# Two-layer encoder with attention, Fourier mixing, cross-attention and gated convolution feed-forward

A Trainium2 kernel in Tile, and a series of changes to it. Each change is traced through the code, then its result is given.

The kernel keeps 256 tokens feature-major in `X` and runs two layers: a mixer of attention and a Fourier branch joined by gates, a cross-attention over `mem`, and a gated feed-forward with a three-tap convolution. Weights are loaded by DMA into `w32` tiles, and `split` turns each into a rounded `hi` (ScalarE) and a remainder `lo` (VectorE), so that three float32r products stand for one float32 product. Results gather in PSUM and are evacuated by ScalarE and VectorE, many through `tmp1` and `tmp2` tiles, while `Sums` builds the sums of squares for the norms over `D`. The generators `ko_as`, `ko_ws` and `memory_key` lay the next projection's work between the steps of `post_pre`. Tile derives all semaphores from the reads and writes, and a tag's slot passes on when every access of the earlier tile is done.

## The inputs

The reference program's inputs, by name, type and shape:

~~~text
x: float32 [1, 256, 2048]
mem: float32 [1, 256, 2048]
mix_pre_g: float32 [2, 2048]
w_in: float32 [2, 2048, 4096]
q_norm_g: float32 [2, 128]
k_norm_g: float32 [2, 128]
w_attn_o: float32 [2, 2048, 2048]
w_four_o: float32 [2, 1024, 2048]
w_gate: float32 [2, 2048, 4096]
b_gate: float32 [2, 4096]
w_mix_o: float32 [2, 2048, 2048]
mix_post_g: float32 [2, 2048]
xa_pre_g: float32 [2, 2048]
mem_norm_g: float32 [2, 2048]
w_xq: float32 [2, 2048, 512]
w_xkv: float32 [2, 2048, 1024]
w_xo: float32 [2, 512, 2048]
xa_post_g: float32 [2, 2048]
ffn_pre_g: float32 [2, 2048]
w_up: float32 [2, 2048, 11264]
conv_w: float32 [2, 3, 11264]
conv_b: float32 [2, 11264]
w_down: float32 [2, 5632, 2048]
ffn_post_g: float32 [2, 2048]
~~~

## The kernel

This version passes the check below.

~~~python
from contextlib import ExitStack
import numpy as np
import concourse.bass as bass
import concourse.tile as tile
from concourse import mybir
from concourse._compat import with_exitstack
F32 = mybir.dt.float32
F32R = mybir.dt.float32r
AF = mybir.ActivationFunctionType
ALU = mybir.AluOpType
AX = mybir.AxisListType
PSUM = bass.MemoryType.PSUM
P = 128
D = 2048
T = 256
L = 2
KT = D // P
NH = 16
NKV = 4
GRP = NH // NKV
DFF = 5632
NQ = 4
QK = DFF // P // NQ
EPS = 1e-6
UW = 2048
HW = 1024
O_MIXPRE, O_MIXPOST, O_XAPRE, O_MEMG, O_XAPOST, O_FFNPRE, O_FFNPOST = range(0, 112, 16)
O_BG, O_CW0, O_CW1, O_CW2, O_CB, O_QG, O_KG, NPAR = 112, 144, 232, 320, 408, 496, 497, 498
C_ID, C_COS, C_SIN, NCON = 0, 128, 384, 640
C_T1, C_CC, C_SC, NDFT = 0, 512, 1024, 1536
@with_exitstack
def encoder(ctx: ExitStack, tc: tile.TileContext, t, out):
    nc = tc.nc
    def pool(name, bufs=1, **kw):
        return ctx.enter_context(tc.tile_pool(name=name, bufs=bufs, **kw))
    cp = pool("const")
    big = pool("big")
    wp = pool("weights", 2)
    t1 = pool("tmp1", 5)
    t2 = pool("tmp2", 5)
    sm = pool("small", 4)
    ps_mm = pool("ps_mm", 4, space=PSUM)
    ps_sc = pool("ps_sc", 2, space=PSUM)
    ps_pt = pool("ps_pt", 1, space=PSUM)
    ps_pv = pool("ps_pv", 1, space=PSUM)
    ones = cp.tile([P, P], F32, tag="ones", name="ones")
    nc.vector.memset(ones, 1.0)
    eps_t = cp.tile([P, 1], F32, tag="eps", name="eps_t")
    nc.vector.memset(eps_t, EPS)
    zero_t = cp.tile([P, 2], F32, tag="zero", name="zero_t")
    nc.vector.memset(zero_t, 0.0)
    con = cp.tile([P, NCON], F32, tag="con", name="con")
    ident = con[:, C_ID : C_ID + P]
    cos_t = con[:, C_COS : C_COS + T]
    sin_t = con[:, C_SIN : C_SIN + T]
    mk = cp.tile([P, 2, T], F32, tag="mk", name="mk")
    pars = [cp.tile([P, NPAR], F32, tag=f"par{l}", name=f"par{l}") for l in range(L)]
    X = big.tile([P, KT, T], F32, tag="X", name="X")
    def load_x(k, n):
        nc.sync.dma_start(X[:, k : k + n], t["x"][:, k * T : (k + n) * T].rearrange("p (k n) -> p k n", k=n))
    def tmp1(name, dt=F32):
        return t1.tile([P, T], dt, tag="t1", name=name)
    def tmp2(name, dt=F32):
        return t2.tile([P, 2, T], dt, tag="t2", name=name)
    def psum(name):
        return ps_mm.tile([P, 512], F32, tag="mm", name=name)
    def psum_pv(name):
        return ps_pv.tile([P, 512], F32, tag="pv", name=name)
    def psum_pt(name):
        return ps_pt.tile([P, 512], F32, tag="pt", name=name)
    def load(src, n=HW):
        w = wp.tile([P, HW], F32, tag="w32", name="w32", bufs=5)
        nc.sync.dma_start(w[:, :n], src)
        return w
    class Unit:
        def __init__(self, src, n=UW):
            self.cuts = [(c, min(HW, n - c)) for c in range(0, n, HW)]
            self.loaded = [load(src[:, c : c + m], m) for c, m in self.cuts]
            self.parts = []
        def split(self, pieces=2):
            i = len(self.parts)
            for (_, m), w in list(zip(self.cuts, self.loaded))[i : i + pieces]:
                hi = wp.tile([P, HW], F32R, tag="whi", name="whi", bufs=4)
                nc.scalar.copy(hi[:, :m], w[:, :m])
                lo = wp.tile([P, HW], F32R, tag="wlo", name="wlo", bufs=3)
                nc.vector.tensor_sub(lo[:, :m], w[:, :m], hi[:, :m].bitcast(F32))
                self.parts.append((hi, lo))
        def __call__(self, col, width=P):
            hi, lo = self.parts[col // HW]
            c = col % HW
            return hi[:, c : c + width], lo[:, c : c + width]
    def unit(src, n=UW):
        w = Unit(src, n)
        w.split()
        return w
    def block(ps, w, col, a, first, last):
        hi, lo = w(col)
        nc.tensor.matmul(ps, hi, a, start=first, stop=False, skip_group_check=True)
        nc.tensor.matmul(ps[:, :T], lo, a[:, 0:T], start=False, stop=last, skip_group_check=True)
    def block_merged(ps, w, col, a, first, last):
        hi, lo = w(col)
        for i, (x, y) in enumerate(((hi, a[:, :T]), (hi, a[:, T:]), (lo, a[:, :T]))):
            nc.tensor.matmul(ps[:, :T], x, y, start=first and i == 0, stop=last and i == 2)
    def flat(a, kt):
        return a[:, kt].rearrange("p s n -> p (s n)")
    def ws_chunk(src, A, nkt, name="ws", blk=block, between=None):
        w = unit(src, nkt * P)
        ps = psum(name)
        for k in range(nkt):
            blk(ps, w, k * P, flat(A, k), k == 0, k == nkt - 1)
            if k == 8 and between is not None:
                between()
        return ps
    def ko_ws(src, A, dst):
        w = Unit(src[0])
        w.split(1)
        yield
        w.split()
        yield
        pss = [psum(f"ko{j}") for j in range(4)]
        for g in range(4):
            ahead = unit(src[g + 1]) if g < 3 else None
            yield
            for k in range(4):
                kt = 4 * g + k
                for j in range(4):
                    block_merged(pss[j], w, k * 512 + j * P, flat(A, kt), kt == 0, kt == KT - 1)
            w = ahead
            if g == 3:
                for j in range(4):
                    nc.scalar.copy(dst[j], pss[j][:, :T])
            yield
    def ko_as(src, A, pss, w0=None):
        w = w0 or Unit(src[0])
        w.split(1)
        yield
        w.split()
        yield
        pss += [psum(f"as{j}") for j in range(2)]
        for g in range(4):
            ahead = unit(src[g + 1]) if g < 3 else None
            yield
            for k in range(4):
                kt = 4 * g + k
                hi, lo = w(k * 512, 512)
                for j in range(2):
                    ah = A[:, kt, 0, j * P : (j + 1) * P]
                    al = A[:, kt, 1, j * P : (j + 1) * P]
                    nc.tensor.matmul(pss[j], ah, hi, start=kt == 0, stop=False)
                    nc.tensor.matmul(pss[j], ah, lo, start=False, stop=False)
                    nc.tensor.matmul(pss[j], al, hi, start=False, stop=kt == KT - 1)
            w = ahead
            yield
    def run(gen):
        for _ in gen:
            pass
    def merge(ps, dst):
        b = tmp1("half")
        nc.scalar.copy(b, ps[:, T : 2 * T])
        nc.vector.tensor_add(dst, ps[:, :T], b)
    def split(src, dst):
        nc.scalar.copy(dst[:, 0], src)
        nc.vector.tensor_sub(dst[:, 1], src, dst[:, 0].bitcast(F32))
    def scaled_split(src, gain, dst):
        nc.scalar.activation(dst[:, 0], src, AF.Copy, scale=gain)
        return nc.vector.scalar_tensor_tensor(
            out=dst[:, 1], in0=src, scalar=gain, in1=dst[:, 0].bitcast(F32), op0=ALU.mult, op1=ALU.subtract
        )
    class Sums:
        def __init__(self, name, ps, ahead, acc=None):
            self.acc = acc if acc is not None else sm.tile([P, 2, T], F32, tag="acc", name=name, bufs=1)
            self.ps = ps
            self.ahead = ahead
            self.n = self.seen = 0
            self.waiting = []
        def add(self, src):
            pair = len(src.shape) == 3
            if self.n < 2 and not (self.n and pair):
                sq = self.acc if pair else self.acc[:, self.n]
            else:
                sq = tmp2("sq") if pair else tmp1("sq1")
            nc.scalar.activation(sq, src, AF.Square)
            if 1 < self.n < self.ahead:
                acc = self.acc if pair else self.acc[:, self.n % 2]
                nc.gpsimd.tensor_add(acc, acc, sq)
            self.n += 2 if pair else 1
            if self.n == self.ahead:
                nc.gpsimd.tensor_add(self.acc[:, 0], self.acc[:, 0], self.acc[:, 1])
                self.waiting.append((self.acc[:, 0], self.n))
            elif self.n > self.ahead:
                self.waiting += [(sq[:, 0], 1), (sq[:, 1], 1)] if pair else [(sq, 1)]
        def flush(self):
            if self.seen == 0 and self.waiting:
                nc.tensor.matmul(self.ps[:, 0:2], ones, zero_t, start=True, stop=False, skip_group_check=True)
            for a, n in self.waiting:
                self.seen += n
                for j in range(2):
                    nc.tensor.matmul(
                        self.ps[:, j : j + 1],
                        a[:, j * P : (j + 1) * P],
                        ones[:, 0:1],
                        start=False,
                        stop=self.seen == KT,
                        skip_group_check=True,
                    )
            self.waiting = []
    def rstd(ps):
        s = sm.tile([P, 2], F32, tag="std_t", name="std_t")
        root = nc.scalar.activation(s, ps[:, 0:2], AF.Sqrt, scale=1.0 / D, bias=eps_t)
        r = sm.tile([P, 2], F32, tag="rstd_t", name="rstd_t")
        nc.vector.reciprocal(r, s)
        return r, root
    def spread(r, ps):
        n = r.shape[1]
        for j in range(n):
            dg = sm.tile([P, P], F32, tag="dg", name="dg", bufs=2)
            i = nc.vector.tensor_scalar_mul(dg, ident, r[:, j : j + 1])
            nc.tensor.matmul(ps[:, j * P : (j + 1) * P], ones, dg, start=True, stop=True, skip_group_check=True)
        return i
    def rsqrt(v, name):
        shape = list(v.shape)
        r = sm.tile(shape, F32, tag=f"{name}_r", name="r", bufs=1)
        nc.scalar.activation(r, v, AF.Sqrt)
        nc.vector.reciprocal(r, r)
        a = sm.tile(shape, F32, tag=f"{name}_a", name="a", bufs=1)
        nc.vector.scalar_tensor_tensor(out=a, in0=v, scalar=-0.5, in1=r, op0=ALU.mult, op1=ALU.mult)
        nc.vector.tensor_mul(a, a, r)
        nc.vector.scalar_tensor_tensor(out=r, in0=a, scalar=1.5, in1=r, op0=ALU.add, op1=ALU.mult)
        return r
    def sqrt_ahead(src):
        j = sm.tile([P, 1], F32, tag="junk", name="junk")
        nc.scalar.activation(j, src, AF.Sqrt)
    class Pre:
        def __init__(self, sums):
            self.sums = sums
        def tokens(self, eps=False):
            self.sums.flush()
            self.t, _ = rstd(self.sums.ps)
            if eps:
                self.et = sm.tile([P, 2], F32, tag="et", name="et", bufs=2)
                nc.vector.tensor_scalar(
                    self.et, self.sums.ps[:, 0:2], EPS / D, EPS * EPS, op0=ALU.mult, op1=ALU.add
                )
        def everywhere(self):
            ps = self.sums.ps
            spread(self.t, ps[:, T:])
            self.b = sm.tile([P, T], F32, tag="rb", name="rb", bufs=1)
            nc.scalar.copy(self.b, ps[:, T:])
    def post_pre(y, ysum, gains, A, feed, fill=None):
        if fill is not None:
            next(fill)
        if feed is not None:
            next(feed)
        ysum.flush()
        ps = ysum.ps
        rt, root = rstd(ps)
        diag = spread(rt, ps[:, T:])
        if fill is not None:
            next(fill)
        if A is not None:
            sums = Sums("acc_pre", psum_pt("ps_pre"), KT)
        R = ps[:, T:]
        for k in range(0, KT, 2):
            for i in range(2 if k == 0 and A is not None else 1):
                kk = slice(i, i + 1) if k == 0 and A is not None else slice(k, k + 2)
                m = kk.stop - kk.start
                d = tmp2("dx")
                nc.vector.tensor_mul(d[:, :m], y[:, kk], R[:, None, :].to_broadcast([P, m, T]))
                on_pool = k > 0 if A is not None else k % 8 != 2 and k != 14
                (nc.gpsimd if on_pool else nc.vector).tensor_add(X[:, kk], X[:, kk], d[:, :m])
                if k == 0 and i == 0:
                    R = tmp1("rb_post")
                    nc.scalar.copy(R, ps[:, T:])
                if A is not None:
                    for c in range(kk.start, kk.stop):
                        lo = scaled_split(X[:, c], gains[c], A[:, c])
                        if c == 0 or c % 4 == 1 or c % 4 == 3:
                            with tc.issue_after(lo.ins):
                                next(feed)
            if A is not None:
                if k >= 4:
                    sums.add(X[:, k - 4 : k - 2])
                if k == 6 and fill is not None:
                    run(fill)
            else:
                nc.sync.dma_start(out[:, k * T : (k + 2) * T].rearrange("p (k n) -> p k n", k=2), X[:, k : k + 2])
        if A is not None:
            for k in (KT - 4, KT - 2):
                sums.add(X[:, k : k + 2])
        return None if A is None else Pre(sums)
    def att_scores(q, k, qs):
        sc = ps_sc.tile([P, 2, T], F32, tag="sc", name="sc")
        for j in range(2):
            nc.tensor.matmul(sc[:, j], q[:, j * P : (j + 1) * P], k, start=True, stop=True)
        mx = sm.tile([P, 2], F32, tag="mx", name="mx")
        nc.vector.tensor_reduce(mx, sc, axis=AX.X, op=ALU.max)
        nb = sm.tile([P, 2], F32, tag="nb", name="nb")
        nc.vector.scalar_tensor_tensor(out=nb, in0=mx, scalar=-1.0, in1=qs, op0=ALU.mult, op1=ALU.mult)
        e = tmp2("e")
        su = sm.tile([P, 2], F32, tag="su", name="su")
        for j in range(2):
            nc.scalar.activation(
                e[:, j], sc[:, j], AF.Exp, scale=qs[:, j : j + 1], bias=nb[:, j : j + 1], accum_out=su[:, j : j + 1]
            )
        ri = sm.tile([P, 2], F32, tag="ri", name="ri")
        nc.vector.reciprocal(ri, su)
        for j in range(2):
            nc.vector.tensor_scalar_mul(e[:, j], e[:, j], ri[:, j : j + 1])
        return e
    def att_out(h, e, v, o):
        pt = psum_pt("pt").rearrange("p (k n) -> p k n", k=2)
        for kt in range(2):
            for j in range(2):
                nc.tensor.transpose(pt[:, kt, j * P : (j + 1) * P], e[:, j, kt * P : (kt + 1) * P], ident)
        et = tmp2("et")
        nc.scalar.copy(et, pt)
        pv = psum_pv("pv")
        for kt in range(2):
            nc.tensor.matmul(pv[:, :T], v(kt), et[:, kt], start=kt == 0, stop=kt == 1)
        nc.scalar.copy(o[:, h, 0], pv[:, :T])
        nc.vector.tensor_sub(o[:, h, 1], pv[:, :T], o[:, h, 0].bitcast(F32))
    def gains_of(p_, g0):
        return [p_[:, g0 + k : g0 + k + 1] for k in range(KT)]
    def operand(name):
        return big.tile([P, KT, 2, T], F32R, tag="A", name=name)
    sqrt_ahead(eps_t)
    par = pars[0]
    nc.sync.dma_start(par[:, :O_MIXPOST], t["par"][0][:, :O_MIXPOST])
    load_x(0, 2)
    w0 = Unit(t["w_vu"][0, 0, 0])
    load_x(2, 2)
    nc.sync.dma_start(par[:, O_MIXPOST:], t["par"][0][:, O_MIXPOST:])
    A = operand("A_mix")
    pss_v = []
    feed = ko_as(t["w_vu"][0, 0], A, pss_v, w0)
    gains = gains_of(par, O_MIXPRE)
    sums = Sums("acc_x", psum_pt("ps_pre"), KT)
    for k in range(KT):
        if k % 4 == 0 and k < 12:
            load_x(k + 4, 4)
        scaled_split(X[:, k], gains[k], A[:, k])
        if k == 1:
            next(feed)
            next(feed)
        if k % 2:
            sums.add(X[:, k - 1 : k + 1])
            next(feed)
    nc.sync.dma_start(con, t["con"])
    pre = Pre(sums)
    for l in range(1, L):
        nc.sync.dma_start(pars[l], t["par"][l])
    rm_b = rm_t = None
    for l in range(L):
        qkvu = big.tile([P, 32, T], F32, tag="C", name="qkvu")
        q_r, k_r = qkvu[:, 0:16], qkvu[:, 16:20]
        v_s = qkvu[:, 20:24].rearrange("p (k a) n -> p k (a n)", k=2)
        u_s = qkvu[:, 24:32].rearrange("p (k a) n -> p k (a n)", k=2)
        hb = sm.tile([P, 2 * KT], F32, tag="hb", name="hb", bufs=1)
        nc.vector.tensor_scalar_mul(hb, par[:, O_BG : O_BG + 2 * KT], 0.5)
        def token_major(pss, dst):
            for j in range(2):
                nc.scalar.activation(dst(j), pss[j], AF.Copy, scale=pre.t[:, j : j + 1])
        pss = []
        feed = ko_as(t["w_vu"][l, 1], A, pss)
        for _ in range(4):
            next(feed)
        pre.tokens(True)
        token_major(pss_v, lambda j: v_s[:, j])
        run(feed)
        token_major(pss, lambda j: u_s[:, j, 0:512])
        pss = []
        run(ko_as(t["w_vu"][l, 2], A, pss))
        pre.everywhere()
        token_major(pss, lambda j: u_s[:, j, 512:1024])
        def rope(raw, g, dst):
            x2 = tmp2("x2")
            for a, b in ((0, 32), (32, 0), (64, 96), (96, 64)):
                nc.scalar.activation(x2[a : a + 32], raw[b : b + 32], AF.Copy, scale=par[b : b + 32, g : g + 1])
            nc.vector.scalar_tensor_tensor(
                out=dst, in0=raw, scalar=par[:, g : g + 1], in1=cos_t[:, None, :].to_broadcast([P, 2, T]),
                op0=ALU.mult, op1=ALU.mult,
            )
            nc.vector.tensor_mul(x2, x2, sin_t[:, None, :].to_broadcast([P, 2, T]))
            nc.vector.tensor_add(dst, dst, x2)
        def heads(w, i, n, g, dst):
            raw = tmp2("raw")
            for j in range(2):
                merge(ws_chunk(w[j], A, KT, name="qk"), raw[:, j])
                if j == 0:
                    yield
            sq = tmp2("hsq")
            nc.scalar.activation(sq, raw, AF.Square)
            rope(raw, g, dst)
            yield
            ps = psum_pv("ps_h")
            for a in range(2):
                for j in range(2):
                    nc.tensor.matmul(
                        ps[:, 2 * a + j : 2 * a + j + 1],
                        sq[:, a, j * P : (j + 1) * P],
                        ones[:, 0:1],
                        start=True,
                        stop=True,
                    )
            nc.vector.scalar_tensor_tensor(
                out=n[:, i : i + 2],
                in0=ps[:, 0:4].rearrange("p (a j) -> p a j", a=2),
                scalar=1.0 / P,
                in1=pre.et[:, None, :].to_broadcast([P, 2, 2]),
                op0=ALU.mult,
                op1=ALU.add,
            )
        kn = sm.tile([P, NKV, 2], F32, tag="kn", name="kn", bufs=1)
        qs = sm.tile([P, NH, 2], F32, tag="qs", name="qs", bufs=1)
        pairs = [(j, kn, O_KG, k_r, 0) for j in range(0, NKV, 2)] + [(j, qs, O_QG, q_r, NKV) for j in range(0, NH, 2)]
        before = None
        for j, n, g, dst, w0 in pairs:
            this = heads([t["w_qk"][l, w0 + j + i] for i in range(2)], j, n, g, dst[:, j : j + 2])
            next(this)
            if before is not None:
                run(before)
            next(this)
            before = this
            if n is qs and j == 0:
                kn = rsqrt(kn, "kn")
            if n is qs and j in (2, 4):
                i = j - 2
                ps = psum_pt("ps_kn")
                spread(kn[:, i : i + 2].rearrange("p a j -> p (a j)"), ps)
                kk = k_r[:, i : i + 2]
                nc.vector.tensor_mul(kk, kk, ps.rearrange("p (a n) -> p a n", a=2))
        dft_s, dft_t = load(t["dft"][:, C_T1:C_CC], 2 * T), load(t["dft"][:, C_CC:NDFT], 4 * T)
        dft_s = dft_s[:, : 2 * T].rearrange("p (k n) -> p k n", k=2)
        dft_c = dft_t[:, : 2 * T].rearrange("p (k n) -> p k n", k=2)
        dft_n = dft_t[:, 2 * T :].rearrange("p (k n) -> p k n", k=2)
        F = big.tile([P, 8, 2, T], F32R, tag="F", name="F")
        def tokens(g):
            ab = tmp2("ab")
            ps = psum("dft1")
            for c in range(2):
                for k in range(2):
                    nc.tensor.matmul(
                        ps[:, c * T : (c + 1) * T],
                        u_s[:, k, (2 * g + c) * P : (2 * g + c + 1) * P],
                        dft_s[:, k],
                        start=k == 0,
                        stop=k == 1,
                    )
            nc.scalar.copy(ab.rearrange("p a n -> p (a n)"), ps)
            return ab
        def channels(g, ab):
            for m in range(2):
                ps = psum("dft2")
                for lo, hi, tab2 in ((0, 129, dft_c), (129, 256, dft_n)):
                    for k in range(2):
                        nc.tensor.matmul(
                            ps[:, lo:hi],
                            tab2[:, k, m * P : (m + 1) * P],
                            ab[:, k, lo:hi],
                            start=k == 0,
                            stop=k == 1,
                        )
                even = tmp1("even")
                nc.scalar.copy(even[:, :129], ps[:, :129])
                f = tmp1("f")
                nc.vector.tensor_sub(f[:, 1:128], even[:, 1:128], ps[:, 129:256])
                nc.vector.tensor_add(f[:, 255:128:-1], even[:, 1:128], ps[:, 129:256])
                nc.vector.tensor_copy(f[:, 0:129:128], even[:, 0:129:128])
                split(f, F[:, 2 * g + m])
        ab = [tokens(0)]
        run(before)
        for g in range(1, 4):
            ab.append(tokens(g))
            channels(g - 1, ab[g - 1])
        qs = rsqrt(qs, "qs")
        nc.vector.tensor_scalar_mul(qs, qs, float(P) ** -0.5)
        channels(3, ab[3])
        O = big.tile([P, NH, 2, T], F32R, tag="B", name="O")
        e = [None] * (NH + 1)
        for h in range(NH + 1):
            if h < NH:
                e[h] = att_scores(q_r[:, h], k_r[:, h // GRP], qs[:, h])
            if h:
                j = (h - 1) // GRP
                att_out(h - 1, e[h - 1], lambda kt, j=j: v_s[:, kt, j * P : (j + 1) * P], O)
        M = big.tile([P, KT, 2, T], F32R, tag="C", name="M")
        fw = None
        for c in range(KT):
            gate = []
            for b in range(2):
                g = tmp1("gate")
                merge(ws_chunk(t["w_g"][l, 2 * c + b], A, KT, name="g"), g)
                nc.vector.tensor_mul(g, g, pre.b)
                gate.append(g)
                nc.scalar.activation(g, g, AF.Tanh, scale=0.5, bias=hb[:, b * KT + c : b * KT + c + 1])
            if c % 2 == 0:
                fw = unit(t["w_fo"][l, c // 2])
            ps = psum("f")
            for k in range(8):
                block(ps, fw, (c % 2) * 1024 + k * P, flat(F, k), k == 0, k == 7)
            f = tmp1("fo")
            merge(ps, f)
            nc.vector.scalar_tensor_tensor(out=gate[1], in0=gate[1], scalar=1.0, in1=f, op0=ALU.add, op1=ALU.mult)
            a = tmp1("ao")
            merge(ws_chunk(t["w_ao"][l, c], O, KT, name="a"), a)
            nc.vector.scalar_tensor_tensor(out=gate[0], in0=gate[0], scalar=1.0, in1=a, op0=ALU.add, op1=ALU.mult)
            nc.vector.tensor_add(gate[0], gate[0], gate[1])
            scaled_split(gate[0], 0.5, M[:, c])
        def projected(src, A_in, nkt, per, g_post, between=None):
            y = big.tile([P, KT, T], F32, tag="F", name="y")
            ysum = Sums("acc_y", psum_pv("ps_post"), KT - 4 if per > 1 else KT - 2)
            gains = gains_of(par, g_post)
            raw = None
            for c0 in range(0, KT, per):
                w = unit(src[c0 // per], per * nkt * P)
                for i in range(per):
                    c = c0 + i
                    ps = psum("y")
                    whole = per > 1 or c == KT - 1
                    for k in range(nkt):
                        (block_merged if whole else block)(
                            ps, w, (i * nkt + k) * P, flat(A_in, k), k == 0, k == nkt - 1
                        )
                        if c == KT - 1 and k == 8:
                            ysum.flush()
                    if whole:
                        ysum.add(ps[:, :T])
                        nc.vector.tensor_scalar_mul(y[:, c], ps[:, :T], gains[c])
                    else:
                        if raw is None:
                            raw = tmp2("yraw")
                        r = raw[:, c % 2]
                        merge(ps, r)
                        nc.scalar.activation(y[:, c], r, AF.Copy, scale=gains[c])
                        if c == KT - 2:
                            ysum.add(r)
                        elif c % 2:
                            ysum.add(raw)
                            raw = None
                    if c == 1:
                        sqrt_ahead(ysum.acc[:, 0, 0:1])
                    if between is not None:
                        between(c)
            return y, ysum
        MA = big.tile([P, KT, 2, T], F32R, tag="B", name="MA")
        msum = Sums("acc_m", psum_pt("ps_m"), KT, mk) if l == 0 else None
        held = []
        def memory(c, MA, p_, msum=None):
            if c % 2 == 0:
                m = tmp2("m")
                nc.sync.dma_start(m, t["mem"][:, c * T : (c + 2) * T].rearrange("p (k n) -> p k n", k=2))
                held[:] = [m]
                if msum is not None:
                    msum.add(m)
            scaled_split(held[0][:, c % 2], p_[:, O_MEMG + c : O_MEMG + c + 1], MA[:, c])
        y, ysum = projected(t["w_mo"][l], M, KT, 1, O_MIXPOST, lambda c: memory(c, MA, par, msum))
        if l == 0:
            ps = msum.ps
            msum.flush()
            r, _ = rstd(ps)
            rm_t = cp.tile([P, 2], F32, tag="rm_t", name="rm_t")
            nc.vector.tensor_copy(rm_t, r)
            spread(rm_t, ps[:, T:])
            rm_b = mk[:, 0]
            nc.scalar.copy(rm_b, ps[:, T:])
        xb = big.tile([P, 16, T], F32, tag="C", name="xb")
        qx, kx = xb[:, 0:4], xb[:, 4:8]
        vx = xb[:, 8:12].rearrange("p (k a) n -> p k (a n)", k=2)
        def memory_key(src, MA, dst):
            w = unit(src)
            yield
            ps = psum_pt("kx")
            for k in range(KT):
                block(ps, w, k * P, flat(MA, k), k == 0, k == KT - 1)
            yield
            merge(ps, dst)
            nc.vector.tensor_mul(dst, dst, rm_b)
        A = operand("A_xa")
        feed = ko_ws(t["w_xq"][l], A, [qx[:, j] for j in range(4)])
        pre = post_pre(y, ysum, gains_of(par, O_XAPRE), A, feed, memory_key(t["w_xk"][l, 1 if l else 0], MA, kx[:, 1 if l else 0]))
        for j in range(2 if l else 1, 4):
            run(memory_key(t["w_xk"][l, j], MA, kx[:, j]))
        if l:
            nc.scalar.copy(kx[:, 0], kx_next)
        pre.tokens()
        qsx = sm.tile([P, 2], F32, tag="qsx", name="qsx")
        nc.vector.tensor_scalar_mul(qsx, pre.t, float(P) ** -0.5)
        ex = [att_scores(qx[:, h], kx[:, h], qsx) for h in range(4)]
        pss = []
        run(ko_as(t["w_xv"][l], MA, pss))
        for j in range(2):
            nc.scalar.activation(vx[:, j], pss[j], AF.Copy, scale=rm_t[:, j : j + 1])
        OX = big.tile([P, 4, 2, T], F32R, tag="A", name="OX")
        for h in range(4):
            att_out(h, ex[h], lambda kt, h=h: vx[:, kt, h * P : (h + 1) * P], OX)
        y, ysum = projected(t["w_xo"][l], OX, 4, 4, O_XAPOST)
        A = operand("A_ff")
        first = [tmp2("up0"), tmp2("up1")]
        first = [first[j // 2][:, j % 2] for j in range(4)]
        feed = ko_ws(t["w_up_ko"][l], A, first)
        pre = post_pre(y, ysum, gains_of(par, O_FFNPRE), A, feed)
        def conv(u, c, name):
            nc.vector.tensor_mul(u, u, pre.b)
            r = tmp1(name)
            nc.scalar.activation(
                r, u, AF.Identity, scale=par[:, O_CW1 + c : O_CW1 + c + 1], bias=par[:, O_CB + c : O_CB + c + 1]
            )
            nc.vector.scalar_tensor_tensor(
                out=r[:, 1:T], in0=u[:, 0 : T - 1], scalar=par[:, O_CW0 + c : O_CW0 + c + 1], in1=r[:, 1:T],
                op0=ALU.mult, op1=ALU.add,
            )
            nc.vector.scalar_tensor_tensor(
                out=r[:, 0 : T - 1], in0=u[:, 1:T], scalar=par[:, O_CW2 + c : O_CW2 + c + 1], in1=r[:, 0 : T - 1],
                op0=ALU.mult, op1=ALU.add,
            )
            return r
        NC = DFF // P
        G = [None] * NQ
        def up(c):
            qt, i = divmod(c, QK)
            if i == 0:
                G[qt] = big.tile([P, QK, 2, T], F32R, tag="C" if qt % 2 == 0 else "B", name="G")
            r = []
            for b in range(2):
                if c < 2:
                    u = first[2 * c + b]
                else:
                    u = tmp1("u")
                    ps = third[b] if c == 2 else ws_chunk(t["w_up"][l, 2 * (c - 2) + b], A, KT, name="up")
                    merge(ps, u)
                r.append(conv(u, b * NC + c, "cv"))
            nc.scalar.activation(r[0], r[0], AF.Gelu_apprx_tanh)
            nc.vector.tensor_mul(r[0], r[0], r[1])
            split(r[0], G[qt][:, i])
        third = [ws_chunk(t["w_up"][l, 0], A, KT, name="up")]
        pre.tokens()
        third.append(ws_chunk(t["w_up"][l, 1], A, KT, name="up"))
        pre.everywhere()
        MA_next = None
        AHEAD = 1
        done = 0
        y = None
        for qt in range(NQ):
            until = min(NC, (qt + 1) * QK + (AHEAD if qt + 1 < NQ else 0))
            for c in range(done, until):
                up(c)
            done = until
            if qt == 0:
                y = big.tile([P, KT, T], F32, tag="F", name="yf")
            if qt == NQ - 1:
                ysum = Sums("acc_f", psum_pv("ps_post"), KT - 2)
                gains = gains_of(par, O_FFNPOST)
            for c in range(KT):
                last = qt == NQ - 1 and c == KT - 1
                ps = ws_chunk(
                    t["w_dn"][l, qt, c], G[qt], QK, "dn", block_merged if last else block, ysum.flush if last else None
                )
                if qt == 0:
                    merge(ps, y[:, c])
                elif last:
                    nc.vector.tensor_add(y[:, c], y[:, c], ps[:, :T])
                else:
                    nc.vector.tensor_add(y[:, c], y[:, c], ps[:, :T])
                    nc.vector.tensor_add(y[:, c], y[:, c], ps[:, T:])
                if qt == NQ - 1:
                    if l + 1 < L:
                        if c == 0:
                            MA_next = big.tile([P, KT, 2, T], F32R, tag="C", name="MA_next")
                        memory(c, MA_next, pars[l + 1])
                    if c == 3:
                        sqrt_ahead(ysum.acc[:, 0, 0:1])
                    if c >= KT - 2:
                        ysum.add(y[:, c])
                        nc.scalar.activation(y[:, c], y[:, c], AF.Copy, scale=gains[c])
                    elif c % 2:
                        ysum.add(y[:, c - 1 : c + 1])
                        for i in (c - 1, c):
                            nc.scalar.activation(y[:, i], y[:, i], AF.Copy, scale=gains[i])
        if l + 1 < L:
            A = operand("A_mix")
            pss_v = []
            feed = ko_as(t["w_vu"][l + 1, 0], A, pss_v)
            kx_next = mk[:, 1]
            fill = memory_key(t["w_xk"][l + 1, 0], MA_next, kx_next)
            pre = post_pre(y, ysum, gains_of(pars[l + 1], O_MIXPRE), A, feed, fill)
            par = pars[l + 1]
        else:
            post_pre(y, ysum, None, None, None)
def _units(w, order, k0, nk):
    k, n = w.shape
    v = w.reshape(k // P, P, n // P, P)[k0 : k0 + nk]
    v = v.transpose(2, 1, 0, 3)
    if order is not None:
        v = v[order]
    return np.ascontiguousarray(v).reshape(v.shape[0], P, nk * P)
def _packed(w, nk, per):
    u = _units(w, None, 0, nk)
    return np.ascontiguousarray(u.reshape(-1, per, P, nk * P).transpose(0, 2, 1, 3)).reshape(-1, P, per * nk * P)
def _outer(w):
    k, n = w.shape
    v = w.reshape(4, 4, P, n // 512, 512).transpose(3, 0, 2, 1, 4)
    return np.ascontiguousarray(v).reshape(n // 512, 4, P, 2048)
def _cols(v):
    return np.ascontiguousarray(v.reshape(-1, P).T)
def _fm(x):
    return np.ascontiguousarray(x.T.reshape(KT, P, T).transpose(1, 0, 2)).reshape(P, KT * T)
def _constants():
    c = np.zeros((P, NCON), np.float32)
    d = np.zeros((P, NDFT), np.float32)
    c[:, C_ID : C_ID + P] = np.eye(P, dtype=np.float32)
    inv = (1.0 / (np.float32(10000.0) ** (np.arange(0, 64, 2, dtype=np.float32) / np.float32(64)))).astype(np.float32)
    tok = np.arange(T)
    pos = np.stack([tok // 64, tok % 64]).astype(np.float32)
    for half in range(2):
        ang = (inv[:, None] * pos[half][None, :]).astype(np.float32).astype(np.float64)
        for part in range(2):
            p0 = half * 64 + part * 32
            c[p0 : p0 + 32, C_COS : C_COS + T] = np.cos(ang)
            c[p0 : p0 + 32, C_SIN : C_SIN + T] = np.sin(ang) * (-1.0 if part == 0 else 1.0)
    n = np.arange(T)
    ang = 2.0 * np.pi * ((n[:, None] * n[None, :]) % T) / T
    s = np.concatenate([np.cos(ang)[:, :129], np.sin(ang)[:, 1:128]], axis=1)
    for col, m in ((C_T1, s), (C_CC, np.cos(ang) / T), (C_SC, np.sin(ang) / T)):
        d[:, col : col + 2 * T] = m.reshape(2, P, T).transpose(1, 0, 2).reshape(P, 2 * T)
    return c, d
def _layout(i):
    NC = DFF // P
    a = {"x": _fm(i["x"][0]), "mem": _fm(i["mem"][0])}
    a["con"], a["dft"] = _constants()
    par = np.zeros((L, P, NPAR), np.float32)
    st = {k: [] for k in ("w_vu", "w_qk", "w_g", "w_fo", "w_ao", "w_mo", "w_xk", "w_xv", "w_xq", "w_xo", "w_up_ko", "w_up", "w_dn")}
    pairs = [b * NC + c for c in range(NC) for b in range(2)]
    for l in range(L):
        for o, n in (
            (O_MIXPRE, "mix_pre_g"), (O_MIXPOST, "mix_post_g"), (O_XAPRE, "xa_pre_g"), (O_MEMG, "mem_norm_g"),
            (O_XAPOST, "xa_post_g"), (O_FFNPRE, "ffn_pre_g"), (O_FFNPOST, "ffn_post_g"), (O_BG, "b_gate"),
            (O_CB, "conv_b"), (O_QG, "q_norm_g"), (O_KG, "k_norm_g"),
        ):
            v = _cols(i[n][l])
            par[l, :, o : o + v.shape[1]] = v
        for j, o in enumerate((O_CW0, O_CW1, O_CW2)):
            par[l, :, o : o + 2 * NC] = _cols(i["conv_w"][l, j])
        w = i["w_in"][l]
        st["w_vu"].append(_outer(w[:, 2560:]))
        st["w_qk"].append(_units(w[:, :2560], list(range(16, 20)) + list(range(16)), 0, KT))
        st["w_g"].append(_units(i["w_gate"][l], [b * KT + c for c in range(KT) for b in range(2)], 0, KT))
        st["w_fo"].append(_packed(i["w_four_o"][l], 8, 2))
        st["w_ao"].append(_units(i["w_attn_o"][l], None, 0, KT))
        st["w_mo"].append(_units(i["w_mix_o"][l], None, 0, KT))
        st["w_xk"].append(_units(i["w_xkv"][l][:, :512], None, 0, KT))
        st["w_xv"].append(_outer(i["w_xkv"][l][:, 512:])[0])
        st["w_xq"].append(_outer(i["w_xq"][l])[0])
        st["w_xo"].append(_packed(i["w_xo"][l], 4, 4))
        w = i["w_up"][l]
        first = np.concatenate([w[:, c * P : (c + 1) * P] for c in pairs[:4]], axis=1)
        st["w_up_ko"].append(_outer(first)[0])
        st["w_up"].append(_units(w, pairs[4:], 0, KT))
        st["w_dn"].append(np.stack([_units(i["w_down"][l], None, q * QK, QK) for q in range(NQ)]))
    a["par"] = par
    for k, v in st.items():
        a[k] = np.stack(v)
    return a
def kernel(**inputs):
    import concourse.bacc as bacc
    from concourse.bass_utils import run_bass_kernel_spmd
    arrays = _layout({k: np.asarray(v) for k, v in inputs.items()})
    nc = bacc.Bacc("TRN2", target_bir_lowering=False, num_devices=1)
    t = {
        k: nc.dram_tensor(f"in_{k}", v.shape, mybir.dt.from_np(v.dtype), kind="ExternalInput").ap()
        for k, v in arrays.items()
    }
    out = nc.dram_tensor("out", (P, KT * T), F32, kind="ExternalOutput").ap()
    with tile.TileContext(nc) as tc:
        encoder(tc, t, out)
    r = run_bass_kernel_spmd(nc, [{f"in_{k}": v for k, v in arrays.items()}], core_ids=[0])
    got = r.results[0]["out"]
    return np.ascontiguousarray(got.reshape(P, KT, T).transpose(1, 0, 2).reshape(D, T).T).reshape(1, T, D)
~~~

## The check

Each version is built for the chip and then run in the instruction-level simulator with its race detector on. The run must end, and the outputs must be finite and agree with the reference within bounds. A version can fail by a data race (a PSUM bank conflict among them), a semaphore race, a deadlock, NaN or inf, wrong values, a read of memory that it has not written, or a refusal by the build. The simulator fills memory that was never written with NaN and refuses most reads of bytes that still belong to an earlier tile. Tile gives a tile its slot at its first write; tiles of one tag take their slots in the order in which the code first writes them, while other ready work may be reordered; a deadlock over slots is found when the kernel is built.

## Change 1, to the kernel above

~~~diff
--- before.py
+++ after.py
@@ -69,7 +69,7 @@
     def psum_pt(name):
         return ps_pt.tile([P, 512], F32, tag="pt", name=name)
     def load(src, n=HW):
-        w = wp.tile([P, HW], F32, tag="w32", name="w32", bufs=5)
+        w = wp.tile([P, HW], F32, tag="w32", name="w32", bufs=6)
         nc.sync.dma_start(w[:, :n], src)
         return w
     class Unit:
@@ -80,7 +80,7 @@
         def split(self, pieces=2):
             i = len(self.parts)
             for (_, m), w in list(zip(self.cuts, self.loaded))[i : i + pieces]:
-                hi = wp.tile([P, HW], F32R, tag="whi", name="whi", bufs=4)
+                hi = wp.tile([P, HW], F32R, tag="whi", name="whi", bufs=3)
                 nc.scalar.copy(hi[:, :m], w[:, :m])
                 lo = wp.tile([P, HW], F32R, tag="wlo", name="wlo", bufs=3)
                 nc.vector.tensor_sub(lo[:, :m], w[:, :m], hi[:, :m].bitcast(F32))
~~~

The change gives the `w32` tag six slots instead of five and the `whi` tag three instead of four, leaving `wlo` at three. Two things are to be checked: whether the `hi` tiles of `fw` and of the `w_ao` unit never need more than three `whi` slots at once, and whether each second `hi` of `ahead` in `ko_as` and `ko_ws` gets its slot from matmuls that can already run.

`fw = unit(t["w_fo"][l, c // 2])` covers 2,048 columns and has two `hi` tiles. The column `(c % 2) * 1024 + k * P` puts an even `c` on the first and the following odd `c` on the second, so the second holds one slot across two iterations. The first is released by the eight blocks on `flat(F, k)`, which read nothing of the `w_ao` unit. That unit, like each `w_g` unit, has two `hi` tiles. One plus two is three, so no tile here waits for a fourth slot.

In `ko_as` and `ko_ws`, `w` has two `hi` tiles and the first of `ahead` takes the third slot. The second of `ahead` needs the slot of `w`'s first, which of the matmuls only those of `k` 0 and 1 read, since `k * 512` is then below 1,024. In `post_pre`, `ahead` is requested after `scaled_split` of chunks 1, 5 and 9, so both `A[:, kt]` operands of those matmuls are produced without it. They use nothing of `ahead`, so they run and free the slot. The two `hi` tiles of `fill` are freed by its own blocks on `MA`, traced before `c` 0. A slot is 4,096 bytes in both tags, so the pool keeps its size.

Verdict: it passes the check.

Result: the version passed the check.

## Change 2, to the kernel above

~~~diff
--- before.py
+++ after.py
@@ -69,7 +69,7 @@
     def psum_pt(name):
         return ps_pt.tile([P, 512], F32, tag="pt", name=name)
     def load(src, n=HW):
-        w = wp.tile([P, HW], F32, tag="w32", name="w32", bufs=5)
+        w = wp.tile([P, HW], F32, tag="w32", name="w32", bufs=4)
         nc.sync.dma_start(w[:, :n], src)
         return w
     class Unit:
@@ -82,7 +82,7 @@
             for (_, m), w in list(zip(self.cuts, self.loaded))[i : i + pieces]:
                 hi = wp.tile([P, HW], F32R, tag="whi", name="whi", bufs=4)
                 nc.scalar.copy(hi[:, :m], w[:, :m])
-                lo = wp.tile([P, HW], F32R, tag="wlo", name="wlo", bufs=3)
+                lo = wp.tile([P, HW], F32R, tag="wlo", name="wlo", bufs=4)
                 nc.vector.tensor_sub(lo[:, :m], w[:, :m], hi[:, :m].bitcast(F32))
                 self.parts.append((hi, lo))
         def __call__(self, col, width=P):
~~~

The change takes one slot from the `w32` tag, leaving four, and gives one to `wlo`, making four. Two things are to be checked: whether every `load` made while `dft_s` and `dft_t` are live can get a `w32` slot, and whether the loads that `Unit` holds before `split` in `post_pre`'s `feed` and `fill` never need more than four.

`dft_s` and `dft_t` take two of the four `w32` slots. Between their loads and `channels(3, ab[3])`, the last reader, the code calls `load` nowhere: `run(before)` has only the head norms left, and `tokens`, `channels` and `rsqrt` load nothing. The next tiles of the tag are the two halves of the first `w_g` unit, which fit the other two slots and are released by their own `split`. A later load that has to wait delays only work that the transform does not read, so nothing leads back to the tables.

In `post_pre`, `next(fill)` runs `unit`, which loads two halves and splits both. `next(feed)` then loads two and splits one. That makes four even before any split has run. The half left over goes in `w.split()` at `c` 0, whose `tensor_sub` follows that chunk's `scaled_split`; this depends on `y`, `ysum` and `X`, on no later load. `ahead` asks for two more slots only at `c` 1, and the halves of `fill`, split already, supply them. The 4,096 bytes moved to `wlo` leave the pool's size unchanged.

Verdict: it passes the check.

Result: the version passed the check.

## Change 3, to the kernel above

~~~diff
--- before.py
+++ after.py
@@ -37,7 +37,7 @@
     big = pool("big")
     wp = pool("weights", 2)
     t1 = pool("tmp1", 5)
-    t2 = pool("tmp2", 5)
+    t2 = pool("tmp2", 4)
     sm = pool("small", 4)
     ps_mm = pool("ps_mm", 4, space=PSUM)
     ps_sc = pool("ps_sc", 2, space=PSUM)
@@ -53,7 +53,6 @@
     ident = con[:, C_ID : C_ID + P]
     cos_t = con[:, C_COS : C_COS + T]
     sin_t = con[:, C_SIN : C_SIN + T]
-    mk = cp.tile([P, 2, T], F32, tag="mk", name="mk")
     pars = [cp.tile([P, NPAR], F32, tag=f"par{l}", name=f"par{l}") for l in range(L)]
     X = big.tile([P, KT, T], F32, tag="X", name="X")
     def load_x(k, n):
@@ -82,7 +81,7 @@
             for (_, m), w in list(zip(self.cuts, self.loaded))[i : i + pieces]:
                 hi = wp.tile([P, HW], F32R, tag="whi", name="whi", bufs=4)
                 nc.scalar.copy(hi[:, :m], w[:, :m])
-                lo = wp.tile([P, HW], F32R, tag="wlo", name="wlo", bufs=3)
+                lo = wp.tile([P, HW], F32R, tag="wlo", name="wlo", bufs=4)
                 nc.vector.tensor_sub(lo[:, :m], w[:, :m], hi[:, :m].bitcast(F32))
                 self.parts.append((hi, lo))
         def __call__(self, col, width=P):
@@ -167,8 +166,8 @@
             out=dst[:, 1], in0=src, scalar=gain, in1=dst[:, 0].bitcast(F32), op0=ALU.mult, op1=ALU.subtract
         )
     class Sums:
-        def __init__(self, name, ps, ahead, acc=None):
-            self.acc = acc if acc is not None else sm.tile([P, 2, T], F32, tag="acc", name=name, bufs=1)
+        def __init__(self, name, ps, ahead):
+            self.acc = sm.tile([P, 2, T], F32, tag="acc", name=name, bufs=1)
             self.ps = ps
             self.ahead = ahead
             self.n = self.seen = 0
@@ -543,7 +542,7 @@
                         between(c)
             return y, ysum
         MA = big.tile([P, KT, 2, T], F32R, tag="B", name="MA")
-        msum = Sums("acc_m", psum_pt("ps_m"), KT, mk) if l == 0 else None
+        msum = Sums("acc_m", psum_pt("ps_m"), KT) if l == 0 else None
         held = []
         def memory(c, MA, p_, msum=None):
             if c % 2 == 0:
@@ -561,7 +560,7 @@
             rm_t = cp.tile([P, 2], F32, tag="rm_t", name="rm_t")
             nc.vector.tensor_copy(rm_t, r)
             spread(rm_t, ps[:, T:])
-            rm_b = mk[:, 0]
+            rm_b = cp.tile([P, T], F32, tag="rm_b", name="rm_b")
             nc.scalar.copy(rm_b, ps[:, T:])
         xb = big.tile([P, 16, T], F32, tag="C", name="xb")
         qx, kx = xb[:, 0:4], xb[:, 4:8]
@@ -680,7 +679,7 @@
             A = operand("A_mix")
             pss_v = []
             feed = ko_as(t["w_vu"][l + 1, 0], A, pss_v)
-            kx_next = mk[:, 1]
+            kx_next = cp.tile([P, T], F32, tag="kx_next", name="kx_next")
             fill = memory_key(t["w_xk"][l + 1, 0], MA_next, kx_next)
             pre = post_pre(y, ysum, gains_of(pars[l + 1], O_MIXPRE), A, feed, fill)
             par = pars[l + 1]
~~~

The change drops `mk`, gives `rm_b` and `kx_next` their own const tiles, puts `msum`'s accumulator in the `acc` tag, cuts `tmp2` to four slots and raises `wlo` to four. Two things are to be checked: whether the four `ex` tiles and `att_out`'s `et` can share four `tmp2` slots, and whether the accumulators of `msum` and `ysum` are never live together in the one `acc` slot.

`ex` holds four `e` tiles and `tmp2` has four slots. In `att_out`, four transposes move `e` into `pt`, in PSUM, before `nc.scalar.copy(et, pt)` first writes `et`. They need no `et`, so head 0's `e` is released and `et` takes its slot; the later heads follow alike. This place holds.

`memory` at `c` 0 writes `msum`'s accumulator into the one `acc` slot, and `ysum.add(raw)` at `c` 1 asks for that slot. It comes free only after `msum.flush()`, so after the `m` of `c` 14 has been added. Meanwhile the `yraw` of columns 0 and 1 waits for its Square into `ysum`'s accumulator, and the `sq` of `ysum` at `c` 3 waits for the `nc.gpsimd.tensor_add` onto it: two `tmp2` slots. At `c` 4 a new `yraw` and a new `m` take the other two.

`msum`'s `sq` for that `m` finds no slot. `m` waits for this `sq`, and the new `yraw` waits for a Square whose `sq` comes later in the tag. `msum` cannot finish, `acc` stays held, and the circle closes.

Verdict: it deadlocks.

Result: the version deadlocked.

~~~text
DeadlockException: Deadlock detected!
Tile acc_y_5307 (needed by I-5412, InstActivation from kernel.py::181) is waiting for a slot of tag 'acc' of pool 'small' (bufs=1); all of that tag's slots are held by acc_m_5304.
Tile sq_5580 (needed by I-5581, InstActivation from kernel.py::181) is waiting for a slot of tag 't2' of pool 'tmp2' (bufs=4); all of that tag's slots are held by m_5578, sq_5523, yraw_5353, yraw_5573.
Tile y_5873 (needed by I-5874, InstMatmult from kernel.py::97) is waiting for a slot of tag 'mm' of pool 'ps_mm' (bufs=4); all of that tag's slots are held by y_5651, y_5708, y_5762, y_5819.
[cut]
~~~

## Change 4, to the kernel above

~~~diff
--- before.py
+++ after.py
@@ -82,7 +82,7 @@
             for (_, m), w in list(zip(self.cuts, self.loaded))[i : i + pieces]:
                 hi = wp.tile([P, HW], F32R, tag="whi", name="whi", bufs=4)
                 nc.scalar.copy(hi[:, :m], w[:, :m])
-                lo = wp.tile([P, HW], F32R, tag="wlo", name="wlo", bufs=3)
+                lo = wp.tile([P, HW], F32R, tag="wlo", name="wlo", bufs=4)
                 nc.vector.tensor_sub(lo[:, :m], w[:, :m], hi[:, :m].bitcast(F32))
                 self.parts.append((hi, lo))
         def __call__(self, col, width=P):
~~~

The change gives the `wlo` tag four slots instead of three and leaves every other tag as it was. Two things are to be checked: whether all the pools together, with one more 4096-byte `wlo` slot, fit in an SBUF partition, and whether a `lo` tile that takes a reused slot is written only after the matmuls on the earlier `lo` have read it.

The pools are opened in the order `const`, `big`, `weights`, `tmp1`, `tmp2`, `small`, and each tile is padded to 32 bytes in a partition. `const` needs 9,248 bytes: `ones` 512, `con` 2,560, `mk` 2,048, two `par` tiles of 2,016 and three tiles of 32. `big` needs 131,072: `X` and `F` 16,384 each, `A`, `B` and `C` 32,768 each. `weights` has 5 + 4 + 4 slots of 4,096, so 53,248. `tmp1` is 5,120 and `tmp2` 10,240. Together that is 208,928.

The Trainium skill (SBUF — State Buffer) gives 224 KiB less 16 KiB of descriptor scratch, 212,992 bytes, so at most 4,064 are left. `small` needs 5,792: `acc` 2,048, `dg` and `rb` 1,024 each, eight tags of four 32-byte slots 1,024, the rest 672.

A `lo` tile is released after its last matmul, and the next `tensor_sub` gets the slot only then, whatever the slot count. That place holds, but `small`, the last pool, lacks at least 1,728 bytes and cannot be placed.

Verdict: the build refuses it.

Result: the version was refused by the build.

~~~text
ValueError: Not enough space for pool "small" with 5.65625 kb per partition, max_allocated=0 in MemoryType.SB. There was 3.8125 kb per partition left
  Pool allocated at kernel.py:35
  line 774, in kernel: encoder(tc, t, out)
~~~

## Change 5, on top of change 2

~~~diff
--- before.py
+++ after.py
@@ -561,7 +561,7 @@
             rm_t = cp.tile([P, 2], F32, tag="rm_t", name="rm_t")
             nc.vector.tensor_copy(rm_t, r)
             spread(rm_t, ps[:, T:])
-            rm_b = mk[:, 0]
+            rm_b = cp.tile([P, T], F32, tag="rm_b", name="rm_b")
             nc.scalar.copy(rm_b, ps[:, T:])
         xb = big.tile([P, 16, T], F32, tag="C", name="xb")
         qx, kx = xb[:, 0:4], xb[:, 4:8]
@@ -680,7 +680,7 @@
             A = operand("A_mix")
             pss_v = []
             feed = ko_as(t["w_vu"][l + 1, 0], A, pss_v)
-            kx_next = mk[:, 1]
+            kx_next = cp.tile([P, T], F32, tag="kx_next", name="kx_next")
             fill = memory_key(t["w_xk"][l + 1, 0], MA_next, kx_next)
             pre = post_pre(y, ysum, gains_of(pars[l + 1], O_MIXPRE), A, feed, fill)
             par = pars[l + 1]
~~~

The change gives `rm_b` and `kx_next` const tiles of their own in place of the two halves of `mk`, which remains as `msum`'s accumulator. Two things are to be checked: whether the pools, with 2048 more bytes per partition, still fit in SBUF, and whether `rm_b` and `kx_next`, each in a one-slot tag, keep their values until the second layer's last read.

With 32-byte padding, `const` was 9,248 bytes in the version it starts from; `rm_b` and `kx_next` add 1,024 each, giving 11,296, with `mk` still counted. `big` is 131,072. `weights` has 4 + 4 + 4 slots of 4,096, so 49,152. `tmp1` is 5,120, `tmp2` 10,240 and `small` 5,792. The sum is 212,672. The Trainium skill (SBUF — State Buffer) leaves about 208 KiB, about 212,800 bytes, after the descriptor scratch, so a little over 100 bytes remain and the pools fit.

`rm_b` is created inside `if l == 0:` and written once, by `nc.scalar.copy(rm_b, ps[:, T:])`. The Python name is set before the layer loop, so `l` 1 reads the same tile in `nc.vector.tensor_mul(dst, dst, rm_b)`. `kx_next` is created under `if l + 1 < L`, true for `l` 0 only; `fill` writes it and `nc.scalar.copy(kx[:, 0], kx_next)` reads it in `l` 1. Each tag gets exactly one tile, so no second tile ever asks for its slot, and both values stay until their last read. `mk` now serves `msum` alone.

Verdict: it passes the check.

Result: the version passed the check.

## Change 6, on top of change 5

~~~diff
--- before.py
+++ after.py
@@ -36,7 +36,7 @@
     cp = pool("const")
     big = pool("big")
     wp = pool("weights", 2)
-    t1 = pool("tmp1", 5)
+    t1 = pool("tmp1", 3)
     t2 = pool("tmp2", 5)
     sm = pool("small", 4)
     ps_mm = pool("ps_mm", 4, space=PSUM)
@@ -53,7 +53,6 @@
     ident = con[:, C_ID : C_ID + P]
     cos_t = con[:, C_COS : C_COS + T]
     sin_t = con[:, C_SIN : C_SIN + T]
-    mk = cp.tile([P, 2, T], F32, tag="mk", name="mk")
     pars = [cp.tile([P, NPAR], F32, tag=f"par{l}", name=f"par{l}") for l in range(L)]
     X = big.tile([P, KT, T], F32, tag="X", name="X")
     def load_x(k, n):
@@ -69,7 +68,7 @@
     def psum_pt(name):
         return ps_pt.tile([P, 512], F32, tag="pt", name=name)
     def load(src, n=HW):
-        w = wp.tile([P, HW], F32, tag="w32", name="w32", bufs=4)
+        w = wp.tile([P, HW], F32, tag="w32", name="w32", bufs=5)
         nc.sync.dma_start(w[:, :n], src)
         return w
     class Unit:
@@ -543,7 +542,7 @@
                         between(c)
             return y, ysum
         MA = big.tile([P, KT, 2, T], F32R, tag="B", name="MA")
-        msum = Sums("acc_m", psum_pt("ps_m"), KT, mk) if l == 0 else None
+        msum = Sums("acc_m", psum_pt("ps_m"), KT) if l == 0 else None
         held = []
         def memory(c, MA, p_, msum=None):
             if c % 2 == 0:
~~~

The change cuts `tmp1` to three slots, raises `w32` to five, and removes `mk`, so that `msum` takes its accumulator from the `acc` tag. Two things are to be checked: whether the two `gate` tiles, `merge`'s `half` and its destination never need more than three `tmp1` slots at once, and whether the accumulators of `msum` and `ysum` never need the one `acc` slot at the same time.

`merge` first writes `half` by `nc.scalar.copy(b, ps[:, T : 2 * T])` and then its destination by `nc.vector.tensor_add(dst, ps[:, :T], b)`. At `c` 0 of the gate loop both `gate` tiles are filled and stay: `gate[1]` at least until the `scalar_tensor_tensor` with `in1=f`, `gate[0]` until the one with `in1=a` and beyond. `merge(ps, f)` then writes a new `half` into the third and last `tmp1` slot.

The next `tensor_add` is the first write of `fo` and the last read of `half`. `fo` needs a fourth slot. `half` is released only by that add, `gate[1]` only after reading `fo`, and `gate[0]` only after `ao`, which follows `fo` in the tag. All three holders wait for `fo`, so the loop deadlocks there.

The second place is also a fault: `msum` takes `acc` at `c` 0 of `projected` and keeps it until its flush, while `ysum` asks at `c` 1 and its waiting tiles fill `tmp2`. It is met later. `yraw` precedes the first `m` in `tmp2`, and it needs all sixteen chunks of `M`, which the stopped loop never writes.

Verdict: it deadlocks.

Result: the version deadlocked.

~~~text
DeadlockException: Deadlock detected!
Tile hb_15258 (needed by I-15259, InstTensorScalarPtr from kernel.py::358) is waiting for a slot of tag 'hb' (without tag= or offset=, a tile's tag is its name) of pool 'small' (bufs=1); all of that tag's slots are held by hb_311.
Tile fo_2505 (needed by I-2508, InstTensorTensor from kernel.py::159) is waiting for a slot of tag 't1' of pool 'tmp1' (bufs=3); all of that tag's slots are held by gate_2374, gate_2425, half_2506.
Tile f_2665 (needed by I-2666, InstMatmult from kernel.py::97) is waiting for a slot of tag 'mm' of pool 'ps_mm' (bufs=4); all of that tag's slots are held by a_2523, f_2488, g_2576, g_2627.
[cut]
~~~

## Change 7, to the kernel above

~~~diff
--- before.py
+++ after.py
@@ -36,7 +36,7 @@
     cp = pool("const")
     big = pool("big")
     wp = pool("weights", 2)
-    t1 = pool("tmp1", 5)
+    t1 = pool("tmp1", 4)
     t2 = pool("tmp2", 5)
     sm = pool("small", 4)
     ps_mm = pool("ps_mm", 4, space=PSUM)
@@ -82,7 +82,7 @@
             for (_, m), w in list(zip(self.cuts, self.loaded))[i : i + pieces]:
                 hi = wp.tile([P, HW], F32R, tag="whi", name="whi", bufs=4)
                 nc.scalar.copy(hi[:, :m], w[:, :m])
-                lo = wp.tile([P, HW], F32R, tag="wlo", name="wlo", bufs=3)
+                lo = wp.tile([P, HW], F32R, tag="wlo", name="wlo", bufs=4)
                 nc.vector.tensor_sub(lo[:, :m], w[:, :m], hi[:, :m].bitcast(F32))
                 self.parts.append((hi, lo))
         def __call__(self, col, width=P):
~~~

The change cuts `tmp1` from five slots to four and raises `wlo` from three to four. Two things are to be checked: whether the two `gate` tiles, `half` and `fo` or `ao` fit together in four `tmp1` slots, and whether the pools, with one 1024-byte slot fewer and one 4096-byte slot more, fit in an SBUF partition.

Once both gates are merged, two `gate` tiles occupy `tmp1`. `merge(ps, f)` adds `half`, and its `tensor_add` writes `fo`: four tiles in four slots. That add releases `half`, and the `scalar_tensor_tensor` on `gate[1]` releases `fo`; neither needs a later `tmp1` tile. A new `half` and `ao` then take the two free slots beside the gates, again four. This place holds.

The pools are opened with `small` last, and tiles are padded to 32 bytes in a partition. `const` is 9,248 bytes, `big` 131,072, `tmp2` 10,240. `weights` now has 5 + 4 + 4 slots of 4,096, so 53,248, and `tmp1` four of 1,024, so 4,096. That is 207,904.

The Trainium skill (SBUF — State Buffer) leaves 224 − 16 = 208 KiB, or 212,992 bytes, so at most 5,088 remain. `small` needs 5,792: `acc` 2,048, `dg` 1,024, `rb` 1,024, eight tags of four 32-byte slots 1,024, and 672 for `et`, `hb` and the `kn` and `qs` tiles. It is at least 704 bytes short, so the build cannot place it.

Verdict: the build refuses it.

Result: the version was refused by the build.

~~~text
ValueError: Not enough space for pool "small" with 5.65625 kb per partition, max_allocated=0 in MemoryType.SB. There was 4.8125 kb per partition left
  Pool allocated at kernel.py:35
  line 774, in kernel: encoder(tc, t, out)
~~~

## Change 8, on top of change 2

~~~diff
--- before.py
+++ after.py
@@ -36,7 +36,7 @@
     cp = pool("const")
     big = pool("big")
     wp = pool("weights", 2)
-    t1 = pool("tmp1", 5)
+    t1 = pool("tmp1", 3)
     t2 = pool("tmp2", 5)
     sm = pool("small", 4)
     ps_mm = pool("ps_mm", 4, space=PSUM)
~~~

The change cuts `tmp1` from five slots to three. Two things are to be checked: whether the `sq1` tiles that `ysum` keeps in `waiting` during the `w_xo` projection can all be written before or as `flush` releases them, and whether the two `gate` tiles, `merge`'s `half` and its destination `fo` never need more than three slots at once.

For `w_xo`, `per` is 4, so `ysum` has `ahead` 12 and the chunks `c` 12 to 15 each leave an `sq1` in `waiting`. `nkt` is 4, so `k == 8` never comes and the flush is the one in `post_pre`. Four tiles meet three slots, but the flush matmuls go tile by tile: those on the `sq1` of `c` 12 need the accumulator, `zero_t` and that tile, not the `sq1` of `c` 15. They can run first and free a slot for it. This place holds.

In the gate loop at `c` 0, both `gate` tiles are filled and stay, which leaves one `tmp1` slot. `merge(ps, f)` writes `half` into it. Then `nc.vector.tensor_add(dst, ps[:, :T], b)` is both the first write of `fo` and the last read of `half`.

`fo` therefore needs a fourth slot. `half` is freed only by that add. `gate[1]` is freed only by the `tensor_add` onto `gate[0]`, which comes after the `scalar_tensor_tensor` that reads `f`. `gate[0]` is needed with `a`, whose tile comes after `fo` in the tag. All three holders wait for `fo`, and `fo` waits for one of them: a deadlock.

Verdict: it deadlocks.

Result: the version deadlocked.

~~~text
DeadlockException: Deadlock detected!
Tile hb_15256 (needed by I-15257, InstTensorScalarPtr from kernel.py::359) is waiting for a slot of tag 'hb' (without tag= or offset=, a tile's tag is its name) of pool 'small' (bufs=1); all of that tag's slots are held by hb_312.
Tile fo_2506 (needed by I-2509, InstTensorTensor from kernel.py::160) is waiting for a slot of tag 't1' of pool 'tmp1' (bufs=3); all of that tag's slots are held by gate_2375, gate_2426, half_2507.
Tile f_2666 (needed by I-2667, InstMatmult from kernel.py::98) is waiting for a slot of tag 'mm' of pool 'ps_mm' (bufs=4); all of that tag's slots are held by a_2524, f_2489, g_2577, g_2628.
[cut]
~~~

## Change 9, to the kernel above

~~~diff
--- before.py
+++ after.py
@@ -36,7 +36,7 @@
     cp = pool("const")
     big = pool("big")
     wp = pool("weights", 2)
-    t1 = pool("tmp1", 5)
+    t1 = pool("tmp1", 4)
     t2 = pool("tmp2", 5)
     sm = pool("small", 4)
     ps_mm = pool("ps_mm", 4, space=PSUM)
~~~

The change cuts `tmp1` from five slots to four. Two things are to be checked: whether the two `gate` tiles, `merge`'s `half` and its destination `fo` or `ao` never need more than four slots at once, and whether the `sq1` tiles that `ysum` keeps in `waiting` during the `w_xo` projection fit in four slots until `flush` reads them.

`merge` writes `half` first and its destination second, and the `tensor_add` that writes the destination releases `half`. With both gates filled, `half` and `fo` make four `tmp1` tiles. `fo` is released by the `scalar_tensor_tensor` with `in1=f`, which needs no further tile. The next `half` and `ao` then stand beside the two gates, again four. `ao` goes with its `scalar_tensor_tensor`, the gates with the `tensor_add` and `scaled_split` that close the iteration. No holder waits for a fifth tile.

For `w_xo`, `ahead` is 12. The `sq1` tiles of `c` 2 to 11 are released by `nc.gpsimd.tensor_add`; those of `c` 12 to 15 stay in `waiting`, four in four slots. `whole` is true there, so no `merge` adds a `half`. With `nkt` 4 the only flush is the one in `post_pre`. Its matmuls read the four tiles and no other `tmp1` tile, and `rb_post`, the next of the tag, comes after them. Elsewhere `up` needs three at once, a finished `cv`, `half` and `u`, and `channels` two, `even` and `f`.

Verdict: it passes the check.

Result: the version passed the check.
